# A change to a kernel

A Trainium2 kernel in raw Bass. Each change is traced through the code before it is run; then its result is given, and at the end why.

## The inputs

From the reference program:

~~~python
D_MODEL = 1024
BATCH = 1
SEQ = 512
DEPTH = 1
CHUNK = 64
N_META = 16
Q_BLOCK = 128
EPS = 1e-6
ROPE_THETA = 10000.0
CONV_W = 256
CONV_K = 3
MLA_HEADS = 8
QK_NOPE = 64
QK_ROPE = 32
QK_HEAD = QK_NOPE + QK_ROPE
V_HEAD = 64
MLA_W = MLA_HEADS * V_HEAD
Q_RANK = 256
KV_RANK = 128
RET_HEADS = 4
RET_HEAD = 64
RET_W = RET_HEADS * RET_HEAD
D_MIX = CONV_W + MLA_W + RET_W
IN_SPLITS = (CONV_W, CONV_W, CONV_W, CONV_W, Q_RANK, KV_RANK, QK_ROPE, MLA_W, RET_W, RET_W, RET_W, RET_W)
D_IN = int(np.sum(IN_SPLITS))
IN_OFFSETS = tuple(int(o) for o in np.cumsum(IN_SPLITS)[:-1])
MEM_LEN = 256
GLA_HEADS = 4
GLA_DK = D_MODEL // 8
GLA_DV = D_MODEL // 4
GLA_GATE_RANK = 16
GLA_GATE_TEMP = 16.0
GLA_CHUNK = 64
DSA_HEADS = 8
DSA_KV_HEADS = 2
DSA_HEAD_DIM = 128
IDX_HEADS = 8
IDX_DIM = 64
IDX_TOPK_MAX = 256
MEM_HEADS = 4
MEM_HEAD_DIM = D_MODEL // 4
N_GROUPS = 4
EXPERTS_PER_GROUP = 4
N_EXPERTS = N_GROUPS * EXPERTS_PER_GROUP
EXPERT_TOPK = 2
D_EXPERT = D_MODEL // 4
def setup_inputs(seed=0):
    out = dict(first_inputs(seed))
    for name, value in second_inputs(seed + 1).items():
        if name != "x":
            out[name + "_2"] = value
    return out
def setup_inputs(seed=0):
    import zlib
    import numpy as np
    out = dict(_drawn_inputs(seed))
    spreads = {}
    factors = {'conv_b': 3.946,
     'q_a_norm': 5.877,
     'kv_a_norm': 3.555,
     'q_norm': 8.0,
     'k_norm': 4.273,
     'g_mem_2': 6.32,
     'gla_norm_2': 31.957,
     'dsa_q_norm_2': 28.918,
     'dsa_k_norm_2': 26.239,
     'idx_k_norm_2': 14.692,
     'mem_q_norm_2': 8.0,
     'mem_k_norm_2': 7.805,
     'b_r1_2': 61.921,
     'b_r2_2': 56.877,
     'b_gla_a2_2': 3.387,
     'g_ffn_2': 8.0}
    for name, (base, spread) in spreads.items():
        noise = np.random.default_rng([zlib.crc32(name.encode()), seed]).standard_normal(out[name].shape)
        drawn = base * np.exp(spread * noise) if base else spread * noise
        out[name] = jnp.asarray(drawn.astype(out[name].dtype))
    for name, factor in factors.items():
        out[name] = (out[name] * factor).astype(out[name].dtype)
    return out
~~~

## The kernel

This version passes the check below. Parts that the changes do not touch are left out, as marked.

~~~python
from contextlib import ExitStack
import numpy as np
import concourse.bass as bass
from concourse import mybir
F32 = mybir.dt.float32
F32R = mybir.dt.float32r
ALU = mybir.AluOpType
ACTF = mybir.ActivationFunctionType
X = mybir.AxisListType.X
P = 128
D = 1024
KC = D // P
SEQ = 512
NT = SEQ // P
# ... lines 15 to 17 left out
CHUNK = 64
QKN, QKR, VH = 64, 32, 64
QKH = QKN + QKR
MLA_H = 8
RET_H, RET_D = 4, 64
MEM = 256
GLA_H, GLA_DV = 4, 256
# ... lines 25 to 28 left out
N_EXP = 16
D_EXP = 256
# ... lines 31 to 33 left out
SPLIT_SLOTS = 4
UNIT = 1024
# ... lines 36 to 54 left out
    def done(self, *keys):
        self.count[self.section] += 1
        for key in keys:
            assert key not in self.at, key
            self.at[key] = (self.section, self.count[self.section])
        return self.sems[self.section], 1
    def after(self, *key):
        section, value = self.known.get(key, (self.section, 1)) if not self.ends else self.known[key]
        return self.sems[section], value
    def end_of(self, section):
        return self.sems[section], self.ends.get(section, 1)
def weight_items(w):
    items = {}
    def add(name, src, cols, chunks=KC, per=2):
        n = sum(b - a for a, b in cols)
        units = []
        for k0 in range(0, chunks, per):
            pieces, at = [], 0
            for a, b in cols:
                pieces.append((at, at + b - a, src[P * k0:P * (k0 + per), a:b].rearrange("(k p) n -> p k n", p=P)))
                at += b - a
            units.append((list(range(k0, k0 + per)), n, pieces))
        items[name] = units
# ... lines 78 to 119 left out
    for e in range(N_EXP):
# ... lines 121 to 127 left out
    for e in range(N_EXP):
        for n in range(2):
            add(f"down{e}{n}", w["w_down_2"][0, e], [(512 * n, 512 * n + 512)], chunks=2)
    return items
E_UNITS = 6
E_SLOTS = 12
def make_order():
    order = [("constants",), ("norm", "h")]
# ... lines 136 to 177 left out
    n = NT * MEM_H
    for j in range(n + 3):
        order += [("mem_values", j - 3)] * (j >= 3) + [("mem_turn", j - 2)] * (2 <= j < n + 2) + [("mem_scores", j)] * (j < n)
    order += [("item", n) for n in ("gate20", "w_o20", "gate21", "w_o21")]
# ... lines 182 to 199 stand in the diff
    return ["start"] + [step[1] for step in order if step[0] == "barrier"]
NORMS = {"h": "ln_w", "h2": "g_mix_2", "ffn": "g_ffn_2", "mem": "g_mem_2"}
def program(nc, w, out, known):
    order = make_order()
    items = weight_items(w)
    units, first_unit = [], {}
    for step in order:
# ... lines 207 to 209 left out
    expert_unit = len(units)
    for e in range(N_EXP):
        units += items[f"expert{e}"] + items[f"down{e}0"] + items[f"down{e}1"]
    with ExitStack() as ctx:
        base = 16512
        def sb(name, shape, at_kb, dt=F32):
            assert base + at_kb * 1024 + 4 * int(np.prod(shape[1:])) <= nc.sbuf_usable_end, name
            return nc.alloc_sbuf_tensor_at(name, shape, dt, offset=base + round(at_kb * 32) * 32)
        def semaphore(name):
            return ctx.enter_context(nc.semaphore(name))
        ps = ctx.enter_context(nc.psum_tensor("ps", [P, 8, 512], F32))
# ... lines 221 to 223 left out
        w_lo = sb("w_lo", [P, SPLIT_SLOTS, UNIT], 32, F32R)
# ... lines 225 to 230 left out
        ident = sb("ident", [P, P], 129.25)
# ... lines 232 to 235 left out
        ones = sb("ones", [P, 2], 131.5)
        ss = sb("ss", [P, 8, 72], 131.75)
        sm = sb("sm", [P, 4, 32], 134)
        SC = 134.5
# ... lines 240 to 334 left out
        mqT = sb("mqT", [P, 8, SEQ], SC + 41.5)
        m_prob = sb("m_prob", [P, 3, MEM], SC + 57.5)
        m_probT = sb("m_probT", [P, 2, MEM], SC + 60.5)
        xs_hi = sb("xs_hi", [P, NT, D], SC, F32R)
# ... lines 339 to 348 stand in the diff
        rt = sb("rt", [P, 16, 16], SC + 57.75)
        combine = sb("combine", [P, NT, N_EXP], SC + 58.75)
# ... lines 351 to 360 stand in the diff
        far_hi = sb("far_hi", [P, 2, UNIT], SC + 16, F32R)
        far_lo = sb("far_lo", [P, 2, UNIT], SC + 24, F32R)
        gap_w = sb("gap_w", [P, 2, UNIT], SC + 40, F32R)
# ... lines 364 to 381 left out
        LAST = "unsort"
        sections = sections_of(order)
        PE = Progress(nc, ctx, "tensor", sections, known)
        ACT = Progress(nc, ctx, "scalar", sections, known)
        DVE = Progress(nc, ctx, "vector", sections, known)
        POOL = Progress(nc, ctx, "gpsimd", sections, known)
# ... lines 388 to 393 left out
        def barrier(eng, section):
            before = sections[sections.index(section) - 1]
            for other in (PE, ACT, DVE, POOL):
# ... lines 397 to 410 left out
        def split_slot(g):
            if g < expert_unit:
                return w_hi[:, g % SPLIT_SLOTS, :], w_lo[:, g % SPLIT_SLOTS, :]
            i = (g - expert_unit) % E_SLOTS
            if i < 8:
                hi, lo = (w_hi, w_lo) if i < 4 else (more_hi, more_lo)
                return hi[:, i % 4, :], lo[:, i % 4, :]
            if i < 10:
                return far_hi[:, i - 8, :], far_lo[:, i - 8, :]
            both = gap_w if i == 10 else end_w
            return both[:, 0, :], both[:, 1, :]
        def slot_free(g):
            if g < expert_unit:
                return ("unit", g - SPLIT_SLOTS) if g >= SPLIT_SLOTS else None
            i = g - expert_unit
            if i >= E_SLOTS:
                return "unit", g - E_SLOTS
            return ("unit", expert_unit - 1) if i < 8 else ("resorted", KC - 1)
# ... lines 429 to 513 left out
        def _(sp):
# ... lines 515 to 517 left out
            sp.dma_start(ident[:, :], w["c_ident"]).then_inc(const_in, 16)
# ... lines 519 to 525 left out
            for g, (chunks, n, pieces) in enumerate(units):
                if g >= RAW_SLOTS:
                    sp.wait_ge(*POOL.after("w_lo", g - RAW_SLOTS))
# ... lines 529 to 536 left out
        def _(pool):
            pool.memset(g_rows[:, :], 0.0).then_inc(zeroed, 1)
            pool.memset(ones[:, :], 1.0).then_inc(zeroed, 1)
# ... lines 540 to 552 left out
            def split_low(upto):
                for g in range(fill[0], upto):
# ... lines 555 to 558 left out
                    pool.tensor_tensor(lo[:, 0:a], raw[:, g % RAW_SLOTS, 0:a], hi[:, 0:a].bitcast(F32),
                                       ALU.subtract).then_inc(*POOL.done(("w_lo", g)))
                fill[0] = max(fill[0], upto)
            def mla_norm_keys(t):
# ... lines 563 to 566 left out
                pool.tensor_tensor(x3, x3, ss[0:rows, 4, at:at + 8].unsqueeze(2).to_broadcast([rows, MLA_H, QKH]),
                                   ALU.mult).then_inc(*POOL.done(("hn1", "k", t)))
                pool.wait_ge(*POOL.after("hn1", "k", t))
                pool.tensor_tensor(x3, x3, qk_gain[0:rows, 1, :].unsqueeze(1).to_broadcast([rows, MLA_H, QKH]),
                                   ALU.mult).then_inc(*POOL.done(("hn2", "k", t)))
# ... lines 572 to 590 left out
        def _(pe):
            readers = {b: [] for b in range(8)}
            def claim(bank, *who):
                for engine, key in readers[bank]:
                    pe.wait_ge(*engine.after(*key))
                readers[bank] = list(who)
            def product(dst, l_hi, l_lo, r_hi, r_lo, start, stop, skip=False):
                pe.matmul(dst, l_hi, r_hi, start=start, stop=False, skip_group_check=skip)
                pe.matmul(dst, l_hi, r_lo, start=False, stop=False, skip_group_check=skip)
                return pe.matmul(dst, l_lo, r_hi, start=False, stop=stop, skip_group_check=skip)
            def item(name):
                its = items[name]
                g0 = first_unit[name]
# ... lines 604 to 621 left out
                for u, (chunks, n, _) in enumerate(its):
                    g = g0 + u
                    pe.wait_ge(*POOL.after("w_lo", g))
                    wh = w_hi[:, g % SPLIT_SLOTS, 0:len(chunks) * n].rearrange("p (k n) -> p k n", n=n)
                    wl = w_lo[:, g % SPLIT_SLOTS, 0:len(chunks) * n].rearrange("p (k n) -> p k n", n=n)
                    n_all = n_acc + meta_row
                    for b in range(n_all):
# ... lines 629 to 631 left out
                        for j, k in enumerate(chunks):
                            first = u == 0 and j == 0 and (b == 0 or not small)
                            last = u == last_u and j == len(chunks) - 1
                            if by_feature:
                                cols = slice(P * b, P * b + P)
                                mm = product(ps[:, bank, :], wh[:, j, cols], wl[:, j, cols],
                                             a_hi[:, k, off:off + SEQ], a_lo[:, k, off:off + SEQ], first, last)
                            else:
                                rows = slice(off + P * b, off + P * b + P) if b < NT else slice(0, P)
                                dst = ps[:, bank, n * b:n * b + n] if small else ps[:, bank, 0:n]
                                mm = product(dst, a_hi[:, k, rows], a_lo[:, k, rows], wh[:, j, :], wl[:, j, :],
# ... lines 643 to 648 left out
                    for b in range(meta_blocks):
                        if u == 0 and b == 0:
                            claim(4, *item_readers(name, "meta"))
                        for j, k in enumerate(chunks):
                            at = P * (b + (2 if name == "latent" else 0))
                            cols = slice(at, at + P)
                            mm = product(ps[:, 4, N_META * b:N_META * (b + 1)], wh[:, j, cols], wl[:, j, cols],
# ... lines 656 to 659 left out
            def norm(name):
                tiles = NORM_TILES[name]
                full = [t for t in tiles if t[2] == P]
                for k in range(KC):
                    bank = 4 + k % 4
                    claim(bank, (DVE, ("lo", name, k)))
                    for i, (_, scaled, _) in enumerate(full):
                        pe.wait_ge(*DVE.after("scaled", name, i))
                        tr = pe.transpose(ps[:, bank, P * i:P * i + P], scaled[:, P * k:P * k + P], ident[:, :])
                    tr.then_inc(*PE.done(("T", name, k)))
                if len(full) < len(tiles):
                    claim(3, (DVE, ("meta_t", name)))
                    pe.wait_ge(*DVE.after("scaled", name, len(full)))
                    for k in range(KC):
                        tr = pe.transpose(ps[:, 3, N_META * k:N_META * (k + 1)], tiles[-1][1][:, P * k:P * k + P],
                                          ident[0:N_META, 0:N_META])
                    tr.then_inc(*PE.done(("T", name, "meta")))
            def attention_transposes(tag, h, width, q_bank, k_bank, q_src, k_src):
                claim(q_bank, (ACT, ("qT", tag, h)))
                for t in range(NT):
                    tr = pe.transpose(ps[0:width, q_bank, P * t:P * t + P], q_src(t), ident[:, :])
# ... lines 681 to 684 left out
                for t in range(NT):
                    tr = pe.transpose(ps[0:width, k_bank + 1, P * t:P * t + P], k_src(t), ident[:, :])
# ... lines 687 to 700 left out
            def mla_turn(j):
# ... lines 702 to 706 left out
                for b in range(t + 1):
                    tr = pe.transpose(ps[:, 6, P * b:P * b + P], prob[:, j % 3, N_META + P * b:N_META + P * (b + 1)], ident[:, :])
                tr.then_inc(*PE.done(("PT", "mla", j)))
            def mla_values(j):
# ... lines 711 to 714 left out
                for b in range(t + 1):
                    mm = pe.matmul(ps[:, 7, P:P + VH], probT[:, j % 2, P * b:P * b + P], v_sb[:, b, VH * h:VH * (h + 1)],
                                   start=False, stop=(b == t))
                mm.then_inc(*PE.done(("O", "mla", j)))
# ... lines 719 to 734 left out
            def ret_values(h):
                pe.wait_ge(*DVE.after("sd", h, "meta"))
                claim(0, (ACT, ("rO", h)))
                for t in range(NT):
                    dst = ps[:, 0, RET_D * t:RET_D * (t + 1)]
                    pe.matmul(dst, sd_m[:, P * t:P * t + P], rv[0:N_META, NT, RET_D * h:RET_D * (h + 1)], start=True, stop=False)
                    for b in range(t + 1):
                        pe.wait_ge(*DVE.after("sd", h, b))
                        mm = pe.matmul(dst, sd[:, b, P * t:P * t + P], rv[:, b, RET_D * h:RET_D * (h + 1)],
                                       start=False, stop=(b == t))
                mm.then_inc(*PE.done(("rO", h)))
            def gla_low():
                pe.wait_ge(*ACT.after("sm2"))
                claim(6, (ACT, ("low_t",)))
                for t in range(NT):
                    tr = pe.transpose(ps[0:16, 6, P * t:P * t + P], sm2[:, t, 0:16], ident[:, :])
                tr.then_inc(*PE.done(("low_t",)))
# ... lines 752 to 758 left out
            def gla_states(h):
# ... lines 760 to 766 left out
                for t in range(NT):
                    tr = pe.transpose(ps[:, 6, P * t:P * t + P], g_ke[:, s, P * t:P * t + P], ident[:, :])
                tr.then_inc(*PE.done(("g_keT", h)))
                claim(7, (DVE, ("g_att", h)))
                for t in range(NT):
                    mm = pe.matmul(ps[:, 7, P * t:P * t + P], g_ki[:, s, P * t:P * t + P], g_qd[:, s, P * t:P * t + P],
                                   start=True, stop=True)
                mm.then_inc(*PE.done(("g_att", h)))
                pe.wait_ge(*ACT.after("g_keT", h))
                for pair in ((0, 2), (1, 3), (4, 6), (5,)):
                    bank = state_bank(pair[0])[0]
                    claim(bank, (DVE, ("g_state", h, pair[-1])))
                    for n in pair:
                        rows = slice(CHUNK * (n % 2), CHUNK * (n % 2) + CHUNK)
                        mm = pe.matmul(ps[:, bank, state_bank(n)[1]], g_keT[rows, s, P * (n // 2):P * (n // 2) + P],
                                       gv[rows, n // 2, GLA_DV * h:GLA_DV * (h + 1)], start=True, stop=True)
                    mm.then_inc(*PE.done(("g_upd", h, bank)))
            def gla_values(h):
                s = h % 2
                pe.wait_ge(*DVE.after("g_att", h))
                for t in range(NT):
# ... lines 788 to 795 left out
                    for half in range(2):
# ... lines 797 to 801 left out
                        mm = pe.matmul(ps[rows, bank, 0:GLA_DV], g_qd[:, s, CHUNK * n:CHUNK * (n + 1)], state[:, n, :],
                                       start=False, stop=True)
                    mm.then_inc(*PE.done(("g_o", h, t)))
            def mix(tag):
                for c in range(KC):
                    bank = 4 + c % 4
                    claim(bank, (DVE, ("mix_lo", tag, c)))
                    for t in range(NT):
                        pe.wait_ge(*MIX_NEEDS(tag, c, t))
                        src = go if tag == "gla" else merged
                        tr = pe.transpose(ps[:, bank, P * t:P * t + P], src[:, t, P * c:P * c + P], ident[:, :])
                    tr.then_inc(*PE.done(("mixT", tag, c)))
            def idx_key():
                claim(6, (ACT, ("ikT",)))
                for t in range(NT):
                    pe.wait_ge(*DVE.after("ik2", t))
                    tr = pe.transpose(ps[:, 6, P * t:P * t + P], ik2[:, t, :], ident[:, :])
                tr.then_inc(*PE.done(("ikT",)))
# ... lines 820 to 829 left out
            def head_transposes(tag, c, src, last_needed):
                bank = 4 + c % 4
                claim(bank, (ACT, (tag, c)))
                for t in range(len(src)):
                    pe.wait_ge(*DVE.after(*last_needed[t]))
                    tr = pe.transpose(ps[:, bank, P * t:P * t + P], src[t], ident[:, :])
                tr.then_inc(*PE.done((tag, c)))
# ... lines 837 to 846 left out
            def dsa_scores(j):
                h, t = divmod(j, NT)
# ... lines 849 to 852 left out
            def dsa_turn(j):
# ... lines 854 to 856 left out
                for b in range(j % NT + 1):
                    tr = pe.transpose(ps[:, bank, P * b:P * b + P], d_prob[:, j % 3, P * b:P * b + P], ident[:, :])
                tr.then_inc(*PE.done(("d_PT", j)))
            def dsa_values(j):
                h, t = divmod(j, NT)
# ... lines 862 to 866 left out
                for b in range(t + 1):
                    mm = pe.matmul(ps[:, bank, P * t:P * t + P], dv[:, b, P * g:P * g + P], d_probT[:, j % 2, P * b:P * b + P],
                                   start=(b == 0), stop=(b == t))
                mm.then_inc(*PE.done(("d_O", j)))
# ... lines 871 to 879 left out
            def mem_scores(j):
                h, t = divmod(j, NT)
                claim(4 + j % 2, (ACT, ("m_exp", j)))
                for c in range(2):
                    mm = pe.matmul(ps[:, 4 + j % 2, 0:MEM], mqT[:, 2 * h + c, P * t:P * t + P], mkT[:, 2 * h + c, :],
                                   start=(c == 0), stop=(c == 1))
                mm.then_inc(*PE.done(("m_S", j)))
            def mem_turn(j):
                pe.wait_ge(*DVE.after("m_norm", j))
                claim(6, (ACT, ("m_PT", j)))
                for b in range(2):
                    tr = pe.transpose(ps[:, 6, P * b:P * b + P], m_prob[:, j % 3, P * b:P * b + P], ident[:, :])
                tr.then_inc(*PE.done(("m_PT", j)))
            def mem_values(j):
                h, t = divmod(j, NT)
                pe.wait_ge(*ACT.after("m_PT", j))
                for c in range(2):
# ... lines 897 to 899 left out
                    for b in range(2):
                        mm = pe.matmul(ps[:, bank, P * t:P * t + P], mv[:, b, 2 * P * h + P * c:2 * P * h + P * (c + 1)],
                                       m_probT[:, j % 2, P * b:P * b + P], start=(b == 0), stop=(b == 1))
                mm.then_inc(*PE.done(("m_O", j)))
            def sort():
                pe.wait_ge(*DVE.after("hot"))
                pe.wait_ge(*POOL.after("all_ones"))
                pe.wait_ge(sort_in, 32)
                claim(6, (DVE, ("counts",)))
                pe.matmul(ps[:, 6, 0:16], before_t[:, :], rt[:, 3, :], start=True, stop=True, skip_group_check=True)
                pe.matmul(ps[:, 6, 16:32], all_ones[:, :], rt[:, 3, :], start=True, stop=True,
# ... lines 911 to 914 left out
                claim(7, (DVE, ("combine_s",)))
                for s in range(NT):
                    for t in range(NT):
                        mm = pe.matmul(ps[:, 7, N_EXP * s:N_EXP * (s + 1)], perm[:, t, P * s:P * s + P].bitcast(F32),
                                       combine[:, t, :], start=(t == 0), stop=(t == NT - 1), skip_group_check=True)
                mm.then_inc(*PE.done(("combine_s",)))
            def resort():
                for t in range(NT):
                    pe.wait_ge(*POOL.after("xs_lo", t))
                for k in range(KC):
                    bank = k % 4
                    claim(bank, (DVE, ("s_lo", k)))
                    for t in range(NT):
                        for i, x in enumerate((xs_hi, xs_lo)):
                            mm = pe.matmul(ps[:, bank, :], x[:, t, P * k:P * k + P], perm[:, t, :], start=(t + i == 0),
                                           stop=(t == NT - 1 and i == 1))
# ... lines 931 to 943 stand in the diff
                    for k in range(KC):
# ... lines 945 to 981 stand in the diff
                    claim(bank, (ACT, ("permT", s)))
                    for t in range(NT):
                        tr = pe.transpose(ps[:, bank, P * t:P * t + P], perm[:, t, P * s:P * s + P].bitcast(F32), ident[:, :])
                    tr.then_inc(*PE.done(("permT", s)))
                for t in range(NT):
                    for n in range(2):
                        bank = (2 + 2 * t + n) % 8
                        claim(bank, (DVE, ("x", LAST, t)))
                        for s in range(NT):
# ... lines 991 to 994 left out
                            mm = pe.matmul(ps[:, bank, :], p, y_lo[:, s, 512 * n:512 * n + 512], start=False, stop=(s == NT - 1))
                        mm.then_inc(*PE.done(("unsorted", t, n)))
            def latent_sums():
# ... lines 998 to 1000 left out
                for t in range(NT):
                    for c in range(2):
                        pe.matmul(ps[:, 6, t:t + 1], cq_sq[:, c, P * t:P * t + P], ones[:, 0:1], start=(c == 0), stop=(c == 1))
                for t in range(NT):
                    pe.matmul(ps[:, 6, NT + t:NT + t + 1], ckv_sq[:, N_META + P * t:N_META + P * (t + 1)], ones[:, 0:1],
                              start=True, stop=True)
                pe.matmul(ps[0:N_META, 6, 8:9], ckv_sq[:, 0:N_META], ones[:, 0:1], start=True,
                          stop=True).then_inc(*PE.done(("lat_ss",)))
            def mix_one():
                for c in range(6):
                    bank = 6 + c % 2
                    claim(bank, (DVE, ("mix_lo", 2 + c)))
                    for t in range(NT):
# ... lines 1014 to 1018 left out
                        tr = pe.transpose(ps[:, bank, P * t:P * t + P], src, ident[:, :])
                    tr.then_inc(*PE.done(("mixT", 2 + c)))
            active = []
            pe.wait_ge(const_in, 80)
            for step, *a in order:
                if step == "constants":
                    pe.wait_ge(gains_in, 16 * n_gain_dmas)
                    claim(7, (DVE, ("gains",)))
                    pe.transpose(ps[:, 7, 0:64], g_rows[:, :], ident[0:64, 0:64]).then_inc(*PE.done(("gains",)))
# ... lines 1028 to 1077 left out
                elif step == "mem_values":
                    mem_values(*a)
                elif step == "sort":
                    sort()
                elif step == "resort":
                    resort()
# ... lines 1084 to 1095 stand in the diff
                    barrier(pe, a[0])
                    PE.section = a[0]
        @block.scalar
        def _(act):
            fill = [0]
            def split_high(upto):
                for g in range(fill[0], upto):
# ... lines 1103 to 1107 left out
                    nc.scalar.activation(split_slot(g)[0][:, 0:a], raw[:, g % RAW_SLOTS, 0:a], ACTF.Copy).then_inc(*ACT.done(("w_hi", g)))
# ... lines 1109 to 1139 left out
            def item(name):
# ... lines 1141 to 1150 left out
                elif name == "conv_b":
                    for b in range(2):
                        act.wait_ge(*PE.after("acc", name, 2 + b))
                        nc.scalar.activation(cz[:, b, :], ps[:, 2 + b, :], ACTF.Silu).then_inc(*ACT.done(("cz", b)))
# ... lines 1155 to 1190 left out
                elif name == "mla_z":
                    for t in range(NT):
                        act.wait_ge(*PE.after("acc", name, t))
                        nc.scalar.activation(z_mla[:, t, :], ps[:, t, :], ACTF.Silu).then_inc(*ACT.done(("z_mla", t)))
                elif name == "ret_vz":
                    for t in range(NT + 1):
# ... lines 1197 to 1199 left out
                        if t < NT:
                            nc.scalar.activation(z_ret[:, t, :], ps[:, t, 256:512], ACTF.Silu).then_inc(*ACT.done(("z_ret", t)))
# ... lines 1202 to 1210 left out
                elif name.startswith(("gla_v", "gla_g")):
                    n = int(name[-1])
                    for t in range(NT):
# ... lines 1214 to 1217 left out
                        else:
                            if n or t >= 2:
                                act.wait_ge(*DVE.after("go", *divmod(NT * n + t - 2, NT), 1))
                            nc.scalar.activation(g_silu[:, t % 2, :], ps[:, t, :], ACTF.Silu).then_inc(*ACT.done(("g_silu", n, t)))
# ... lines 1222 to 1258 left out
                        dst = (mk if n < 2 else mv)[:, t, 512 * (n % 2):512 * (n % 2) + 512]
                        nc.scalar.activation(dst, ps[:, t, :], ACTF.Copy).then_inc(*ACT.done(("mkv", n, t)))
            def resort():
                for k in range(KC):
# ... lines 1263 to 1282 stand in the diff
                    nc.scalar.activation(permT[:, s, :], ps[:, s % 2, :], ACTF.Copy).then_inc(*ACT.done(("permT", s)))
                for s in range(NT):
                    act.wait_ge(*DVE.after("y", NT * (N_EXP - 1) + s))
                    nc.scalar.activation(y_hi[:, s, :], y_exp[:, s, :], ACTF.Copy).then_inc(*ACT.done(("y_hi", s)))
# ... lines 1287 to 1314 left out
            def gla_values(h):
                for t in range(NT):
# ... lines 1317 to 1319 left out
                    if h or t:
                        act.wait_ge(*ACT.after("g_oss", *divmod(NT * h + t - 1, NT)))
# ... lines 1322 to 1400 left out
            def mem_values(j):
                h, t = divmod(j, NT)
# ... lines 1403 to 1406 left out
            def route():
# ... lines 1408 to 1411 left out
            def loads(section):
# ... lines 1413 to 1420 left out
                elif section == "experts":
                    act.dma_start(r_bias[:, 0:4], w["b_r1_2"][0].partition_broadcast(P)).then_inc(route_in, 16)
                    act.dma_start(r_bias[:, 4:20], w["b_r2_2"][0].partition_broadcast(P)).then_inc(route_in, 16)
                    act.dma_start(iota[:, :], w["c_iota"].partition_broadcast(P)).then_inc(sort_in, 16)
                    act.dma_start(before_t[:, :], w["c_before"]).then_inc(sort_in, 16)
# ... lines 1426 to 1474 left out
            steps = {"mla_sums": mla_sums, "mla_scores": mla_scores, "mla_turn": mla_turn, "ret_values": ret_values,
                     "ret_norm": ret_norm, "mix_one": mix_one, "gla_low": gla_low, "gla_decays": gla_decays,
                     "gla_states": gla_states, "gla_values": gla_values, "mix": mix, "idx_key": idx_key,
# ... lines 1478 to 1484 stand in the diff
                    if b:
                        act.wait_ge(*DVE.after("gate_sum", b - 1, n, NT - 1))
                    else:
# ... lines 1488 to 1490 left out
                if step == "item":
                    split_high(min(expert_unit, first_unit[a[0]] + len(items[a[0]]) + 2))
# ... lines 1493 to 1501 left out
                elif step == "weights":
                    split_high(min(len(units), expert_unit + a[0]))
# ... lines 1504 to 1516 left out
                elif step in steps:
                    steps[step](*a)
# ... lines 1519 to 1523 left out
        def _(dve):
# ... lines 1525 to 1534 left out
            def norm(name):
# ... lines 1536 to 1547 left out
                for k in range(KC):
                    dve.wait_ge(*ACT.after("hi", name, k))
                    dve.scalar_tensor_tensor(lo[:, k, off:off + n], ps[:, 4 + k % 4, 0:n], col(NORMS[name], k),
                                             hi[:, k, off:off + n].bitcast(F32), ALU.mult,
                                             ALU.subtract).then_inc(*DVE.done(("lo", name, k)))
                if name == "h":
# ... lines 1554 to 1558 left out
                    dve.tensor_tensor(act_lo[:, :, 0:N_META], meta_t[:, :, :], act_hi[:, :, 0:N_META].bitcast(F32),
                                      ALU.subtract).then_inc(*DVE.done(("meta_lo", name)))
            def low_part(key, lo, src, hi, gain=1.0):
                return dve.scalar_tensor_tensor(lo, src, gain, hi.bitcast(F32), ALU.mult,
                                                ALU.subtract).then_inc(*DVE.done(key))
            turned = []
            def rope_turn(key, x, out, rows, heads, half, t, cos, sin):
# ... lines 1566 to 1578 left out
                dve.tensor_tensor(out[:, :, 0:half], tmp[0], tmp[1], ALU.subtract).then_inc(*DVE.done((*key, 4)))
# ... lines 1580 to 1683 left out
            def gla_decays(h):
# ... lines 1685 to 1692 left out
                dve.scalar_tensor_tensor(gz[:, :], gz[:, :], 0.0, gex[:, :], ALU.min, ALU.subtract).then_inc(*DVE.done(("g_la0", h)))
# ... lines 1694 to 1840 left out
            def mem_values(j):
# ... lines 1842 to 1847 left out
            def route():
                step_at = [0]
                def link(ins, *name):
                    step_at[0] += 1
                    ins.then_inc(*DVE.done(("route", step_at[0]), *name))
                    dve.wait_ge(*DVE.after("route", step_at[0]))
# ... lines 1854 to 1868 left out
                dve.tensor_tensor(four(2), g, one(0), ALU.subtract).then_inc(*DVE.done(("r_g",)))
# ... lines 1870 to 1877 left out
                dve.tensor_tensor(rt[:, 9, 0:4], rt[:, 10, 0:4], rt[:, 5, 0:4], ALU.subtract).then_inc(*DVE.done(("r_d",)))
# ... lines 1879 to 1889 left out
            def sort():
                step_at = [0]
                def link(ins):
                    step_at[0] += 1
                    ins.then_inc(*DVE.done(("sort", step_at[0])))
                    dve.wait_ge(*DVE.after("sort", step_at[0]))
# ... lines 1896 to 1904 left out
                link(dve.tensor_tensor(so[:, 3, :], so[:, 2, :], so[:, 1, :], ALU.subtract))
# ... lines 1906 to 1911 left out
                for t in range(NT):
                    dve.tensor_scalar(perm[:, t, :], iota[:, :], so[:, 5, t:t + 1], None,
                                      ALU.is_equal).then_inc(*DVE.done(("perm", t)))
                link(dve.tensor_tensor(by_group(6), by_group(2)[:, :, NT - 1:NT].to_broadcast([P, 4, NT]),
                                       iota[:, 0:SEQ:P].unsqueeze(1).to_broadcast([P, 4, NT]), ALU.is_gt))
                link(dve.tensor_tensor(by_group(7), by_group(3)[:, :, 0:1].to_broadcast([P, 4, NT]),
                                       iota[:, P - 1:SEQ:P].unsqueeze(1).to_broadcast([P, 4, NT]), ALU.is_le))
                link(dve.tensor_tensor(so[:, 6, :], so[:, 6, :], so[:, 7, :], ALU.mult))
                dve.tensor_copy(flags[:, :], so[:, 6, :]).then_inc(*DVE.done(("flags",)))
                dve.wait_ge(*PE.after("combine_s"))
                dve.tensor_copy(combine_s[:, :, :], ps[:, 7, 0:NT * N_EXP].rearrange("p (t n) -> p t n", n=N_EXP)
                                ).then_inc(*DVE.done(("combine_s",)))
                dve.wait_ge(*DVE.after("combine_s"))
            def resort():
                for k in range(KC):
                    dve.wait_ge(*ACT.after("s_hi", k))
                    low_part(("s_lo", k), mix_lo[:, k, :], ps[:, k % 4, :], mix_hi[:, k, :], col("g_ffn_2", k))
                for t in range(NT):
# ... lines 1930 to 1966 stand in the diff
                    dve.tensor_tensor(y_lo[:, s, :], y_exp[:, s, :], y_hi[:, s, :].bitcast(F32),
                                      ALU.subtract).then_inc(*DVE.done(("y_lo", s)))
                for t in range(NT):
                    for n in range(2):
# ... lines 1971 to 2024 left out
            def mla_norm(t):
                rows = P if t < NT else N_META
                for kind, x in (("q", q_sb), ("k", k_sb)):
# ... lines 2028 to 2037 left out
                    else:
                        dve.wait_ge(*POOL.after("hn2", "k", t))
# ... lines 2040 to 2059 left out
            def mla_values(j):
                h, t = divmod(j, NT)
# ... lines 2062 to 2094 left out
                             1.0 if c < 4 else col("ret_norm"))
            steps = {"item": item, "norm": norm, "conv": conv, "latent_sums": latent_sums, "mla_sums": mla_sums,
                     "mla_norm": mla_norm, "mla_scores": mla_scores, "mla_turn": mla_turn, "mla_values": mla_values,
                     "ret_scores": ret_scores, "ret_norm": ret_norm, "mix_one": mix_one, "gla_decays": gla_decays,
# ... lines 2099 to 2105 stand in the diff
                if step == "constants":
                    dve.wait_ge(*PE.after("gains"))
                    dve.tensor_copy(gains[:, :], ps[:, 7, 0:64]).then_inc(*DVE.done(("gains",)))
                    dve.wait_ge(*DVE.after("gains"))
# ... lines 2110 to 2123 left out
                elif step in steps:
                    steps[step](*a)
# ... lines 2126 to 2128 left out
        for engine, p in (("tensor", PE), ("scalar", ACT), ("vector", DVE), ("gpsimd", POOL)):
            known[engine] = p.at
            known[engine + " ends"] = p.count
def constants():
# ... lines 2133 to 2152 left out
    mm = np.arange(N_META)[:, None]
    decay_m = np.stack([np.exp(g * (c + N_META - mm)) for g in log_g]) * RET_D ** -0.5
# ... lines 2155 to 2185 left out
~~~

## The check

Each version is built for the chip and then run in the instruction-level simulator with its race detector on. The run must end, and the outputs must be finite and agree with the reference within bounds. A version can fail by a data race, a semaphore race, a deadlock, NaN or inf, wrong values, a read of memory that it has not written, or a refusal by the build. The simulator fills memory that was never written with NaN and refuses most reads of bytes that still belong to an earlier tile.

## Change 1, to the kernel above

~~~diff
--- before.py
+++ after.py
@@ -182,18 +182,13 @@
     order += [("mix", "merged"), ("item", "w_out20"), ("item", "w_out21")]
     order += [("barrier", "experts"), ("norm", "ffn"), ("split_x",), ("item", "router"), ("weights", 4), ("route",)]
     order += [("sort",), ("resort",), ("weights", E_UNITS)]
-    n = NT * N_EXP
-    for v in range(n + 3):
-        if v < n:
-            order += [("up", v)]
-        if v >= 3:
-            order += [("down", v - 3)]
-        if 2 <= v < n + 2:
-            order += [("turn", v - 2)]
-        if v >= 3:
-            order += [("add", v - 3)]
-        if v < n and v % NT:
+    for v in range(NT * N_EXP):
+        if v >= NT and v // NT % 4 == 0:
+            order += [("finish", v - NT)]
+        order += [("visit", v)]
+        if v % NT:
             order += [("weights", E_UNITS * (v // NT + 1) + 2 * (v % NT))]
+    order += [("finish", NT * (N_EXP - 1) + s) for s in range(NT)]
     order += [("unsort",)]
     return order
 def sections_of(order):
@@ -339,10 +334,8 @@
         xs_lo = sb("xs_lo", [P, NT, D], SC + 16, F32R)
         y_exp = sb("y_exp", [P, NT, D], SC)
         perm = sb("perm", [P, NT, SEQ], SC + 32, F32R)
-        hid = sb("hid", [P, 3, D_EXP], SC + 48)
-        e_silu = sb("e_silu", [P, 2, D_EXP], SC + 51)
-        hid_hi = sb("hid_hi", [P, 2, D_EXP], SC + 53, F32R)
-        hid_lo = sb("hid_lo", [P, 2, D_EXP], SC + 55, F32R)
+        hid_hi = sb("hid_hi", [P, NT, D_EXP], SC + 48, F32R)
+        hid_lo = sb("hid_lo", [P, NT, D_EXP], SC + 52, F32R)
         rl = sb("rl", [P, NT, 20], SC + 57)
         r_bias = sb("r_bias", [P, 20], SC + 57.5)
         rank = sb("rank", [P, 4], SC + 57.625)
@@ -351,10 +344,12 @@
         combine_s = sb("combine_s", [P, NT, N_EXP], SC + 59)
         so = sb("so", [P, 8, 16], SC + 59.25)
         flags = sb("flags", [P, 16], SC + 59.75, mybir.dt.int32)
-        skipped = sb("skipped", [1, 3, NT * N_EXP], SC + 72)
-        iota = sb("iota", [P, SEQ], SC + 60)
-        before_t = sb("before_t", [P, P], SC + 62)
-        all_ones = sb("all_ones", [P, P], SC + 62.5)
+        hid = sb("hid", [P, 2, D_EXP], SC + 60)
+        e_silu = sb("e_silu", [P, 2, D_EXP], SC + 62)
+        skipped = sb("skipped", [1, 2, NT * N_EXP], SC + 72)
+        iota = sb("iota", [P, SEQ], SC + 48)
+        before_t = sb("before_t", [P, P], SC + 50)
+        all_ones = sb("all_ones", [P, P], SC + 50.5)
         permT = sb("permT", [P, NT, SEQ], 48, F32R)
         more_hi = sb("more_hi", [P, 4, UNIT], 48, F32R)
         more_lo = sb("more_lo", [P, 4, UNIT], 64, F32R)
@@ -931,13 +926,28 @@
                     mm.then_inc(*PE.done(("resorted", k)))
             def flag(v):
                 return active[NT * (v // NT // 4) + v % NT] != 0
-            def skip(done):
-                pe.matmul(ps[0:1, 3, 0:1], ones[:, 0:1], ones[:, 0:1], start=True, stop=True).then_inc(*done)
-            def up(v):
+            def skip(done, steps):
+                pe.matmul(ps[0:1, 3, 0:1], ones[:, 0:1], ones[:, 0:1], start=True, stop=True).then_inc(done[0], steps)
+            def down(v):
+                e, s = divmod(v, NT)
+                g0 = expert_unit + E_UNITS * e + 4
+                b0 = 4 + 2 * (v % 2)
+                pe.wait_ge(*POOL.after("w_lo", g0 + 1))
+                pe.wait_ge(*DVE.after("hid_lo", v))
+                claim(b0, (DVE, ("y", v)))
+                claim(b0 + 1, (DVE, ("y", v)))
+                for n in range(2):
+                    wh, wl = split_slot(g0 + n)
+                    for c in range(2):
+                        mm = product(ps[:, b0 + n, :], hid_hi[:, s, P * c:P * c + P], hid_lo[:, s, P * c:P * c + P],
+                                     wh[:, 512 * c:512 * c + 512], wl[:, 512 * c:512 * c + 512], c == 0, c == 1)
+                done = PE.done(("down", v), *([("unit", g0 + i) for i in range(2)] if s == NT - 1 else []))
+                mm.then_inc(*done)
+                return done
+            def visit(v):
                 e, s = divmod(v, NT)
                 g0 = expert_unit + E_UNITS * e
                 bank = v % 2
-                done = PE.done(("up", v), *([("unit", g0 + i) for i in range(4)] if s == NT - 1 else []))
                 with pe.If(flag(v)):
                     pe.wait_ge(*POOL.after("w_lo", g0 + 3))
                     claim(bank, (ACT, ("e_silu", v)), (DVE, ("hid", v)))
@@ -945,37 +955,22 @@
                         wh, wl = [x[:, 512 * (k % 2):512 * (k % 2) + 512] for x in split_slot(g0 + k // 2)]
                         rows = slice(P * s, P * s + P)
                         mm = product(ps[:, bank, :], mix_hi[:, k, rows], mix_lo[:, k, rows], wh, wl, k == 0, k == KC - 1)
-                    mm.then_inc(*done)
-                with pe.Else():
-                    skip(done)
-            def turn(v):
-                done = PE.done(("turn", v))
-                with pe.If(flag(v)):
+                    mm.then_inc(*PE.done(("up", v), *([("unit", g0 + i) for i in range(4)] if s == NT - 1 else [])))
+                    if e % 4:
+                        down(v - NT)
                     pe.wait_ge(*DVE.after("hid", v))
                     claim(2, (ACT, ("hid_hi", v)), (DVE, ("hid_lo", v)))
                     for c in range(2):
-                        tr = pe.transpose(ps[:, 2, P * c:P * c + P], hid[:, v % 3, P * c:P * c + P], ident[:, :])
+                        tr = pe.transpose(ps[:, 2, P * c:P * c + P], hid[:, v % 2, P * c:P * c + P], ident[:, :])
+                    done = PE.done(("turn", v))
                     tr.then_inc(*done)
                 with pe.Else():
-                    skip(done)
-            def down(v):
-                e, s = divmod(v, NT)
-                g0 = expert_unit + E_UNITS * e + 4
-                b0 = 4 + 2 * (v % 2)
-                done = PE.done(("down", v), *([("unit", g0 + i) for i in range(2)] if s == NT - 1 else []))
+                    skip(done, 3 if e % 4 else 2)
+            def finish(v):
                 with pe.If(flag(v)):
-                    pe.wait_ge(*POOL.after("w_lo", g0 + 1))
-                    pe.wait_ge(*DVE.after("hid_lo", v))
-                    claim(b0, (DVE, ("y", v)))
-                    claim(b0 + 1, (DVE, ("y", v)))
-                    for n in range(2):
-                        wh, wl = split_slot(g0 + n)
-                        for c in range(2):
-                            mm = product(ps[:, b0 + n, :], hid_hi[:, v % 2, P * c:P * c + P], hid_lo[:, v % 2, P * c:P * c + P],
-                                         wh[:, 512 * c:512 * c + 512], wl[:, 512 * c:512 * c + 512], c == 0, c == 1)
-                    mm.then_inc(*done)
+                    done = down(v)
                 with pe.Else():
-                    skip(done)
+                    skip(done, 1)
             def unsort():
                 for s in range(NT):
                     bank = s % 2
@@ -1084,12 +1079,10 @@
                     pe.wait_ge(*DVE.after("flags"))
                     active = [pe.value_load(flags[0:1, i:i + 1], min_val=0, max_val=1) for i in range(16)]
                     pe.wait_ge(*DVE.after("s_lo", KC - 1))
-                elif step == "up":
-                    up(*a)
-                elif step == "turn":
-                    turn(*a)
-                elif step == "down":
-                    down(*a)
+                elif step == "visit":
+                    visit(*a)
+                elif step == "finish":
+                    finish(*a)
                 elif step == "unsort":
                     unsort()
                 elif step == "barrier":
@@ -1263,20 +1256,19 @@
                     act.wait_ge(*PE.after("resorted", k))
                     nc.scalar.activation(mix_hi[:, k, :], ps[:, k % 4, :], ACTF.Copy,
                                          scale=col("g_ffn_2", k)).then_inc(*ACT.done(("s_hi", k)))
-            def up(v):
+            def visit(v):
                 act.wait_ge(*PE.after("up", v))
                 if v >= 2:
                     act.wait_ge(*ACT.after("e_silu", v - 2))
                     act.wait_ge(*DVE.after("hid", v - 2))
-                done = ACT.done(("e_silu", v))
-                nc.scalar.activation(e_silu[:, v % 2, :], ps[:, v % 2, 0:D_EXP], ACTF.Silu).then_inc(*done)
-            def turn(v):
+                nc.scalar.activation(e_silu[:, v % 2, :], ps[:, v % 2, 0:D_EXP], ACTF.Silu).then_inc(*ACT.done(("e_silu", v)))
                 act.wait_ge(*PE.after("turn", v))
-                if v >= 2:
-                    act.wait_ge(*ACT.after("hid_hi", v - 2))
-                    act.wait_ge(*PE.after("down", v - 2))
-                done = ACT.done(("hid_hi", v))
-                nc.scalar.activation(hid_hi[:, v % 2, :], ps[:, 2, 0:D_EXP], ACTF.Copy).then_inc(*done)
+                if v:
+                    act.wait_ge(*DVE.after("hid_lo", v - 1))
+                if v >= NT:
+                    act.wait_ge(*ACT.after("hid_hi", v - NT))
+                    act.wait_ge(*PE.after("down", v - NT))
+                nc.scalar.activation(hid_hi[:, v % NT, :], ps[:, 2, 0:D_EXP], ACTF.Copy).then_inc(*ACT.done(("hid_hi", v)))
             def unsort():
                 for s in range(NT):
                     act.wait_ge(*PE.after("permT", s))
@@ -1478,7 +1470,7 @@
                      "idx_scores": idx_scores, "dsa_prepare": dsa_prepare, "dsa_scores": dsa_scores,
                      "dsa_turn": dsa_turn, "dsa_values": dsa_values, "mem_prepare": mem_prepare,
                      "mem_scores": mem_scores, "mem_turn": mem_turn, "mem_values": mem_values, "route": route,
-                     "up": up, "turn": turn, "unsort": unsort}
+                     "visit": visit, "unsort": unsort}
             for step, *a in order:
                 if step == "item" and a[0].startswith("gate"):
                     b, n = int(a[0][4]), int(a[0][5])
@@ -1930,37 +1922,39 @@
                     dve.memset(y_exp[:, t, :], 0.0).then_inc(*DVE.done(("y", t - NT)))
             def flag(v):
                 return active[NT * (v // NT // 4) + v % NT] != 0
-            def skip(i, v, done):
-                dve.tensor_scalar(skipped[0:1, i, v:v + 1], ones[0:1, 0:1], 1.0, None, ALU.mult).then_inc(*done)
-            def up(v):
-                done = DVE.done(("hid", v))
+            def skip(i, v, done, steps):
+                dve.tensor_scalar(skipped[0:1, i, v:v + 1], ones[0:1, 0:1], 1.0, None, ALU.mult).then_inc(done[0], steps)
+            def add(v):
+                e, s = divmod(v, NT)
+                dve.wait_ge(*PE.after("down", v))
+                dve.wait_ge(*DVE.after("y", v - NT))
+                for n in range(2):
+                    y = y_exp[:, s, 512 * n:512 * n + 512]
+                    op = dve.scalar_tensor_tensor(y, ps[:, 4 + 2 * (v % 2) + n, :], combine_s[:, s, e:e + 1], y, ALU.mult, ALU.add)
+                done = DVE.done(("y", v))
+                op.then_inc(*done)
+                return done
+            def visit(v):
+                e, s = divmod(v, NT)
                 with dve.If(flag(v)):
                     dve.wait_ge(*ACT.after("e_silu", v))
-                    if v >= 3:
-                        dve.wait_ge(*PE.after("turn", v - 3))
-                    dve.tensor_tensor(hid[:, v % 3, :], ps[:, v % 2, D_EXP:2 * D_EXP], e_silu[:, v % 2, :], ALU.mult).then_inc(*done)
+                    if v >= 2:
+                        dve.wait_ge(*PE.after("turn", v - 2))
+                    dve.tensor_tensor(hid[:, v % 2, :], ps[:, v % 2, D_EXP:2 * D_EXP], e_silu[:, v % 2, :],
+                                      ALU.mult).then_inc(*DVE.done(("hid", v)))
+                    dve.wait_ge(*ACT.after("hid_hi", v))
+                    done = DVE.done(("hid_lo", v))
+                    dve.scalar_tensor_tensor(hid_lo[:, s, :], ps[:, 2, 0:D_EXP], 1.0, hid_hi[:, s, :].bitcast(F32),
+                                             ALU.mult, ALU.subtract).then_inc(*done)
+                    if e % 4:
+                        done = add(v - NT)
                 with dve.Else():
-                    skip(0, v, done)
-            def turn(v):
-                done = DVE.done(("hid_lo", v))
+                    skip(0, v, done, 3 if e % 4 else 2)
+            def finish(v):
                 with dve.If(flag(v)):
-                    dve.wait_ge(*ACT.after("hid_hi", v))
-                    dve.scalar_tensor_tensor(hid_lo[:, v % 2, :], ps[:, 2, 0:D_EXP], 1.0,
-                                             hid_hi[:, v % 2, :].bitcast(F32), ALU.mult, ALU.subtract).then_inc(*done)
+                    done = add(v)
                 with dve.Else():
-                    skip(1, v, done)
-            def add(v):
-                e, s = divmod(v, NT)
-                done = DVE.done(("y", v))
-                with dve.If(flag(v)):
-                    dve.wait_ge(*PE.after("down", v))
-                    dve.wait_ge(*DVE.after("y", v - NT))
-                    for n in range(2):
-                        y = y_exp[:, s, 512 * n:512 * n + 512]
-                        op = dve.scalar_tensor_tensor(y, ps[:, 4 + 2 * (v % 2) + n, :], combine_s[:, s, e:e + 1], y, ALU.mult, ALU.add)
-                    op.then_inc(*done)
-                with dve.Else():
-                    skip(2, v, done)
+                    skip(1, v, done, 1)
             def unsort():
                 for s in range(NT):
                     dve.wait_ge(*ACT.after("y_hi", s))
@@ -2099,7 +2093,7 @@
                      "gla_states": gla_states, "gla_rstd": gla_rstd, "mix": mix, "idx_key": idx_key,
                      "idx_scores": idx_scores, "dsa_prepare": dsa_prepare, "dsa_scores": dsa_scores,
                      "dsa_values": dsa_values, "mem_prepare": mem_prepare, "mem_scores": mem_scores,
-                     "mem_values": mem_values, "route": route, "sort": sort, "up": up, "turn": turn, "add": add,
+                     "mem_values": mem_values, "route": route, "sort": sort, "visit": visit, "finish": finish,
                      "unsort": unsort}
             active = []
             for step, *a in order:
~~~

### Trace

1. Hunks in order.
   - `make_order`: the `up`/`turn`/`down`/`add` pipeline becomes `finish`/`visit`.
   - SBUF: `hid_hi` and `hid_lo` get NT slots at SC+48 and SC+52. `hid` gets 2 slots at SC+60 and `e_silu` goes to SC+62. `iota`, `before_t` and `all_ones` go to SC+48, 50 and 50.5. `skipped` gets 2 rows.
   - Tensor engine: one `If` per visit does up (bank v%2), down of v-NT (banks 4 to 7) and transposes (bank 2). The `Else` adds 3 or 2 at once.
   - Scalar engine: `visit` makes `e_silu`, then `hid_hi`, with a new wait on `hid_lo` v-1.
   - Vector engine: `visit` makes `hid`, `hid_lo` and, if `e % 4`, y of v-NT. `finish` makes y alone.
   - Dispatch and step tables follow.

2. Do the counts agree on both branches? On the tensor engine an active visit with e%4 != 0 calls `PE.done` for up, down(v-NT) and turn: three calls, each attached to one matmul or transpose. `skip(done, 3 if e % 4 else 2)` adds 3. For e = 0, 4, 8, 12 it is up and turn, two. On the vector engine: hid, hid_lo, y gives 3, otherwise 2. `finish` has one call and `skip(..., 1)`. Tracing both branches calls `done` once per key, because `Else` makes none. The counts match.

3. Can an increment of 3 let a waiter through early? Suppose visit 5 is skipped with the tensor count at c: up 5, down 1 and turn 5 become c+1 to c+3 together. Nothing earlier is outstanding, since the Trainium skill's TensorE page says matmuls start and complete in program order. On the vector engine the skip op enters a strict FIFO queue with a drain between ops. As for legality, the Trainium skill's main page lists compute semaphores as incremented by 1. The printed lines do not show whether the builder refuses 3; `then_inc` takes a value and the total is what the waits compare. This remains a small unknown.

4. Are the flags consistent? `flag(v)` is `active[NT*(e//4)+s]`. Visit 4 (e=1, s=0) does down(0): both use active[0]. Visit 16 (e=4) uses active[4], and down(12) uses active[0], but that one is issued as `("finish", 12)` before visit 16 under `flag(12)`. The last finishes are 60 to 63. Each v from 0 to 63 gets exactly one down and one add: e%4 in 1..3 covers v-NT for e-1, and finish covers e-1 = 3, 7, 11, and then 15.

5. Deadlock inside a visit? Take v=5, active. Tensor: up 5, then down 1 waits `hid_lo` 1, produced in the vector engine's visit 1. It claims banks 6 and 7. Then it waits `hid` 5. Vector: waits `e_silu` 5, which needs only up 5, already incremented by its own matmul, and turn 3. Then `hid` 5, turn 5, `hid_hi` 5, `hid_lo` 5, y 1. Scalar: turn 5, `hid_lo` 4, `hid_hi` 1, down 1. Each wait points at an earlier item, so there is no cycle. For v=0 the optional waits are absent; for v=4, y(-4) comes from the `memset` keys `("y", t - NT)`. At v=63, finishes 60 to 63 follow and wait only for `hid_lo` of visits already issued.

6. Do the delayed downs starve weights? Before visit (e,0), weights reach 6e+6 relative units, so all of expert e is split. After visit (e,1) units 6e+6 and 6e+7 need 6e-6 and 6e-5, up units of e-1, freed by up(e-1,3). After (e,2), units 6e-4 and 6e-3 are freed by the same up. After (e,3), units 6e+10 and 6e+11 need 6e-2 and 6e-1, the down units of e-1, freed by down(e-1,3). That now sits in the tensor engine's visit (e,3), or in a finish before it, and needs no new weight. The scalar engine has waited for it in the same visit. For e=0, units 8 to 11 wait for `resorted`. Closed.

7. Bank 2: readers are `hid_hi` v (scalar) and `hid_lo` v (vector). The scalar read is unconditional, so in a skipped visit v after an active v-1 it could meet the vector read of v-1; `act.wait_ge(*DVE.after("hid_lo", v - 1))` orders them. The tensor write at the next active visit waits for both readers through `claim(2, ...)`, whose list is the traced v-1. Banks 0 and 1: scalar v waits `hid` v-2, and the claim waits `e_silu` and `hid` v-2. Banks 4 to 7 alternate by parity, and claim waits y of v-2 in down order. Bank 3 takes skip writes after `s_lo` KC-1.

8. Slot reuse. `hid_hi[s]` of v overwrites v-NT: scalar waits down v-NT, even when skipped. `hid_lo[s]`: vector waits `hid_hi` v, which followed that same down wait, so the order is transitive. `hid[v%2]`: vector waits turn v-2, the only reader. `e_silu[v%2]`: scalar waits `hid` v-2. `down` reads slot s of v-NT before turn v increments, so scalar cannot yet overwrite. The removed waits (turn v-3, down v-2) matched the old depths 3 and 2 and are replaced accordingly.

9. Addresses. `hid_hi` takes 4*256*4 = 4096 bytes, SC+48 to 52; `hid_lo` reaches 56, `rl` begins at 57. `hid` 60 to 62, `e_silu` 62 to 64, clear of `flags` at 59.75. `iota` 48 to 50, `before_t` to 50.5, `all_ones` to 51, all under `hid_hi` slots 0 to 2. The first `hid_hi` write follows turn 0. Both `before_t` and `all_ones` are read by tensor matmuls of `sort`, which complete earlier. `iota`'s last read precedes `flags`, which the tensor engine waits for before any visit. `mqT` (SC+41.5 to 57.5) held those bytes before the "experts" barrier. The `all_ones` memset is in left-out lines, as is `end_w`; `skipped` at SC+72 fits `end_w` at 64 to 72, but that place is unseen.

10. Unwritten reads in skipped visits? Scalar reads banks 0, 1 and 2, whole from `resort` at least. `hid` and `hid_lo` are read only under the flag that wrote them. `skipped` is written at rows 0 and 1 of 2, column v < 64.

11. Arithmetic: the operands, `combine_s[:, s, e:e + 1]` and the per-slot sum order over e are unchanged; `y_hi` waits y 60+s, issued by the finishes. Values should stay the same.

12. Weighing: no fault follows from printed lines. The riskiest new access is the scalar engine's unconditional write of `hid_hi[:, v % NT, :]`, closed by its wait on `("down", v - NT)`. Remaining doubt lies in the increment of 3 and in unseen neighbours of SC+48 to 51 and SC+62 to 64 within the section. The forecast is a pass.

Verdict before the run: it passes the check (chance of passing: 84 in 100).

### Result

The version passed the check.

## Why change 1 passed

A near version failed with a data race:

~~~text
PsumBankConflict: PSUM bank conflict (core 0): DVE READ(ps) and the earlier Activation READ(ps) both use PSUM bank 2, partitions 0-31, and nothing orders them: the earlier instruction is Activation instruction #795 and engine DVE is only synchronized with Activation instructions through #791.
Prior Instruction I-13897 : ACT Activation wait:S[tensor_done_experts]>=28 out=[dt.float32r@hid_hi_164_set+512:[[1024, 128], [1, 256]]] in=[dt.float32@ps_set+1024:[[4096, 128], [1, 256]], 0, 1, 0] func=ActivationFunctionType.Copy  update:S[scalar_done_experts]++1
[cut]
~~~

From that version to this one:

~~~diff
--- before.py
+++ after.py
@@ -1264,4 +1264,6 @@
                 nc.scalar.activation(e_silu[:, v % 2, :], ps[:, v % 2, 0:D_EXP], ACTF.Silu).then_inc(*ACT.done(("e_silu", v)))
                 act.wait_ge(*PE.after("turn", v))
+                if v:
+                    act.wait_ge(*DVE.after("hid_lo", v - 1))
                 if v >= NT:
                     act.wait_ge(*ACT.after("hid_hi", v - NT))
~~~

The easiest place to break is PSUM bank 2 in a skipped visit. The tensor engine's `Else` raises `turn` v at once and makes no claim, while the scalar engine still reads bank 2 for `hid_hi`. If visit v-1 was active, the vector engine may still be reading bank 2 for `hid_lo` v-1. The line that keeps this right is `act.wait_ge(*DVE.after("hid_lo", v - 1))`.

The near version differs only by lacking that wait. Its message names two bank 2 reads, `Activation READ(ps)` and `DVE READ(ps)`. Output `hid_hi_164_set+512` is slot 2 (2 × 256), and `ps_set+1024` is bank 2 (2 × 512). The printed wait is for 28 on `tensor_done_experts`, the semaphore that carries both `turn` and `down`. The `norm` and `resort` steps of this section already make 8 counts each, so the waits of visit 6, the next user of slot 2, would need at least 32. This is therefore `hid_hi` of visit 2, and the other read is most likely `hid_lo` of visit 1.

The older kernel was ordered differently. Its loop issued `down` v-1 before `turn` v, and an active `down` waited for `hid_lo` v-1. Here `down(v - NT)` gives no such order.

The deciding rule, that two engines may not use one bank and quadrant at once, reads included, comes from the message and from the Trainium skill's PSUM page.

The trace in hindsight. Step 7 decided it: "it could meet the vector read of v-1" is the near version's conflict, and it quotes the closing wait. Step 5 says "only" twice where the code has more waits: `e_silu` 5 also waits for `e_silu` 3 and `hid` 3, and an active finish also waits for `w_lo` and, through `claim`, for the earlier `y`. All of these point backwards too, so its finding of no cycle stands. Recounted and correct: increments of 3 or 2, the unit reuse at distance 12, banks 6 and 7 for `down(1)`, 4096 bytes per split buffer, and finishes 60 to 63. The pass settles for the build and simulator the doubt of step 3 about an increment of 3; on a chip this is not run. It also settles the doubts of step 9 about the `all_ones` memset and `end_w`; its "`end_w` at 64 to 72" rested on an unseen line.

To carry over. When a skipped branch raises its semaphores early while another engine's read of a shared PSUM bank stays unconditional, check that this engine also waits for the bank's other reader from the previous step. Check this again when a reordering removes a consumer whose wait supplied that order.
